# Attention probability transposes and mask-splits handled two units at a time in both blocks

A Trainium2 kernel in raw Bass, reviewed for correctness before it was run.

## The reference

~~~python
import jax, jax.numpy as jnp
from jax import lax
import numpy as np
D_MODEL = 1024
BATCH = 1
SEQ = 512
DEPTH = 1
GRID_W = 64
NA_WIDTH = D_MODEL // 2
NA_HEADS = 8
NA_HEAD_DIM = NA_WIDTH // NA_HEADS
WIN_ROWS_MAX = 8
WIN_COLS = 16
POOL_WIDTH = D_MODEL - NA_WIDTH
POOL_WINDOWS = (2, 4, 8, 16)
POOL_GROUPS = len(POOL_WINDOWS)
POOL_GROUP_DIM = POOL_WIDTH // POOL_GROUPS
MIX_WIDTH = NA_WIDTH + POOL_WIDTH
IN_WIDTH = 3 * NA_WIDTH + POOL_WIDTH
D_FF = -(-8 * D_MODEL // (3 * 256)) * 256
EPS = 1e-6
def rms_norm(x, g):
    xf = x.astype(jnp.float32)
    y = xf * lax.rsqrt(jnp.mean(xf * xf, axis=-1, keepdims=True) + EPS)
    return (y * g.astype(jnp.float32)).astype(x.dtype)
def neighbourhood_attention(q, k, v, rpb):
    B, T, H, Dh = q.shape
    rows = T // GRID_W
    wr = min(WIN_ROWS_MAX, rows)
    q = q.reshape(B, rows, GRID_W, H, Dh)
    k = k.reshape(B, rows, GRID_W, H, Dh)
    v = v.reshape(B, rows, GRID_W, H, Dh)
    row_start = jnp.clip(jnp.arange(rows) - wr // 2, 0, rows - wr)
    cols = jnp.arange(GRID_W)
    col_idx = jnp.clip(cols - WIN_COLS // 2, 0, GRID_W - WIN_COLS)[:, None] + jnp.arange(WIN_COLS)
    col_rel = col_idx - cols[:, None] + (WIN_COLS - 1)
    rpb_cols = rpb.astype(jnp.float32)[:, :, col_rel]
    scale = Dh ** -0.5
    def one_row(r):
        rs = row_start[r]
        kb = lax.dynamic_slice_in_dim(k, rs, wr, axis=1)
        vb = lax.dynamic_slice_in_dim(v, rs, wr, axis=1)
        kg = kb[:, :, col_idx]
        vg = vb[:, :, col_idx]
        qr = lax.dynamic_index_in_dim(q, r, axis=1, keepdims=False)
        row_rel = rs + jnp.arange(wr) - r + (WIN_ROWS_MAX - 1)
        bias = jnp.transpose(rpb_cols[:, row_rel], (0, 2, 1, 3))
        s = jnp.einsum('bqhd,bwqkhd->bhqwk', qr, kg,
                       preferred_element_type=jnp.float32) * scale + bias[None]
        p = jax.nn.softmax(s.reshape(B, H, GRID_W, wr * WIN_COLS), axis=-1)
        p = p.reshape(B, H, GRID_W, wr, WIN_COLS).astype(v.dtype)
        return jnp.einsum('bhqwk,bwqkhd->bqhd', p, vg)
    out = lax.map(one_row, jnp.arange(rows))
    return jnp.moveaxis(out, 0, 1).reshape(B, T, H * Dh)
def multiscale_pool(u, w_pool, pool_scale):
    B, T, C = u.shape
    uf = u.astype(jnp.float32)
    csum = jnp.concatenate([jnp.zeros((B, 1, C), jnp.float32), jnp.cumsum(uf, axis=1)], axis=1)
    t = jnp.arange(T)
    outs = []
    for g, w in enumerate(POOL_WINDOWS):
        sl = slice(g * POOL_GROUP_DIM, (g + 1) * POOL_GROUP_DIM)
        lo = jnp.clip(t - w // 2, 0, T)
        hi = jnp.clip(t + w // 2, 0, T)
        cg = csum[:, :, sl]
        mean = (cg[:, hi] - cg[:, lo]) / (hi - lo).astype(jnp.float32)[:, None]
        outs.append(mean - uf[:, :, sl])
    d = jnp.stack(outs, axis=2).astype(u.dtype)
    y = jnp.einsum('btgc,gcd->btgd', d, w_pool).reshape(B, T, C)
    return y * pool_scale
def first_inputs(seed: int = 0) -> dict:
    key = jax.random.key(seed)
    ks = jax.random.split(key, 14)
    f32 = jnp.float32
    nrm = lambda k, shape, fan_in: jax.random.normal(k, shape, f32) * fan_in ** -0.5
    gain = lambda k, shape: 1.0 + 0.02 * jax.random.normal(k, shape, f32)
    return {
        "x": jax.random.normal(ks[0], (BATCH, SEQ, D_MODEL), f32),
        "norm1_g": gain(ks[1], (DEPTH, D_MODEL)),
        "w_in": nrm(ks[2], (DEPTH, D_MODEL, IN_WIDTH), D_MODEL),
        "q_norm_g": gain(ks[3], (DEPTH, NA_HEAD_DIM)),
        "k_norm_g": gain(ks[4], (DEPTH, NA_HEAD_DIM)),
        "rpb": 0.1 * jax.random.normal(ks[5], (DEPTH, NA_HEADS, 2 * WIN_ROWS_MAX - 1, 2 * WIN_COLS - 1), f32),
        "w_pool": nrm(ks[6], (DEPTH, POOL_GROUPS, POOL_GROUP_DIM, POOL_GROUP_DIM), POOL_GROUP_DIM),
        "pool_scale": gain(ks[7], (DEPTH, POOL_WIDTH)),
        "w_out": nrm(ks[8], (DEPTH, MIX_WIDTH, D_MODEL), MIX_WIDTH),
        "norm2_g": gain(ks[9], (DEPTH, D_MODEL)),
        "w_gate": nrm(ks[10], (DEPTH, D_MODEL, D_FF), D_MODEL),
        "w_up": nrm(ks[11], (DEPTH, D_MODEL, D_FF), D_MODEL),
        "w_down": nrm(ks[12], (DEPTH, D_FF, D_MODEL), D_FF),
    }
def first_block(x, norm1_g, w_in, q_norm_g, k_norm_g, rpb, w_pool, pool_scale, w_out,
              norm2_g, w_gate, w_up, w_down):
    B, T, _ = x.shape
    for l in range(DEPTH):
        h = rms_norm(x, norm1_g[l])
        proj = h @ w_in[l]
        q = proj[..., :NA_WIDTH].reshape(B, T, NA_HEADS, NA_HEAD_DIM)
        k = proj[..., NA_WIDTH:2 * NA_WIDTH].reshape(B, T, NA_HEADS, NA_HEAD_DIM)
        v = proj[..., 2 * NA_WIDTH:3 * NA_WIDTH].reshape(B, T, NA_HEADS, NA_HEAD_DIM)
        u = proj[..., 3 * NA_WIDTH:]
        q = rms_norm(q, q_norm_g[l])
        k = rms_norm(k, k_norm_g[l])
        a = neighbourhood_attention(q, k, v, rpb[l])
        p = multiscale_pool(u, w_pool[l], pool_scale[l])
        x = x + jnp.concatenate([a, p], axis=-1) @ w_out[l]
        h2 = rms_norm(x, norm2_g[l])
        x = x + (jax.nn.silu(h2 @ w_gate[l]) * (h2 @ w_up[l])) @ w_down[l]
    return x
HEAD_DIM = 64
N_HEADS = 8
N_KV_HEADS = 2
GROUP = N_HEADS // N_KV_HEADS
WINDOW = 128
BLOCK = 128
ATTN_SCALE = HEAD_DIM ** -0.5
ATTN_WIDTH = N_HEADS * HEAD_DIM
KV_WIDTH = N_KV_HEADS * HEAD_DIM
CONV_GROUPS = 8
CONV_WIDTH = CONV_GROUPS * 64
CONV_K = 3
IN_WIDTH_2 = ATTN_WIDTH + 2 * KV_WIDTH + 3 * CONV_WIDTH + 2 * D_MODEL
D_FF_2 = 2816
FFN_CONV_K = 3
NORM_EPS = 1e-5
def rms_norm_2(x, g):
    xf = x.astype(jnp.float32)
    y = xf * lax.rsqrt(jnp.mean(xf * xf, axis=-1, keepdims=True) + NORM_EPS)
    return (y * g.astype(jnp.float32)).astype(x.dtype)
def causal_depthwise_conv(x, w):
    k_width, ch = w.shape
    return lax.conv_general_dilated(
        x, w[:, None, :].astype(x.dtype), window_strides=(1,), padding=((k_width - 1, 0),),
        dimension_numbers=("NWC", "WIO", "NWC"), feature_group_count=ch)
def sliding_window_attention(q, k, v, sinks):
    b, s, _ = q.shape
    nb = s // BLOCK
    q = q.reshape(b, nb, BLOCK, N_KV_HEADS, GROUP, HEAD_DIM)
    k = k.reshape(b, nb, BLOCK, N_KV_HEADS, HEAD_DIM)
    v = v.reshape(b, nb, BLOCK, N_KV_HEADS, HEAD_DIM)
    def with_prev(t):
        prev = jnp.pad(t, ((0, 0), (1, 0), (0, 0), (0, 0), (0, 0)))[:, :-1]
        return jnp.concatenate([prev, t], axis=2)
    kw, vw = with_prev(k), with_prev(v)
    scores = jnp.einsum("bnqhgd,bnkhd->bnhgqk", q, kw).astype(jnp.float32) * ATTN_SCALE
    qi = jnp.arange(BLOCK)[:, None]
    kj = jnp.arange(2 * BLOCK)[None, :]
    dist = qi + BLOCK - kj
    band = (dist >= 0) & (dist < WINDOW)
    real = (jnp.arange(nb)[:, None, None] > 0) | (kj[None] >= BLOCK)
    mask = band[None] & real
    scores = jnp.where(mask[None, :, None, None], scores, -jnp.inf)
    sink = jnp.broadcast_to(sinks.astype(jnp.float32).reshape(1, 1, N_KV_HEADS, GROUP, 1, 1),
                            scores.shape[:-1] + (1,))
    probs = jax.nn.softmax(jnp.concatenate([scores, sink], axis=-1), axis=-1)[..., :-1]
    out = jnp.einsum("bnhgqk,bnkhd->bnqhgd", probs.astype(v.dtype), vw)
    return out.reshape(b, s, ATTN_WIDTH)
def second_inputs(seed: int = 0) -> dict:
    key = jax.random.key(seed)
    ks = jax.random.split(key, 16)
    f32 = jnp.float32
    def nrm(k, shape, scale):
        return jax.random.normal(k, shape, f32) * scale
    return {
        "x": nrm(ks[0], (BATCH, SEQ, D_MODEL), 1.0),
        "mix_norm": 1.0 + nrm(ks[1], (DEPTH, D_MODEL), 0.02),
        "w_in": nrm(ks[2], (DEPTH, D_MODEL, IN_WIDTH_2), D_MODEL ** -0.5),
        "b_in": nrm(ks[3], (DEPTH, IN_WIDTH_2), 0.02),
        "sinks": nrm(ks[4], (DEPTH, N_HEADS), 0.5),
        "conv_w": nrm(ks[5], (DEPTH, CONV_K, CONV_WIDTH), CONV_K ** -0.5),
        "w_attn_branch": nrm(ks[6], (DEPTH, ATTN_WIDTH, D_MODEL), ATTN_WIDTH ** -0.5),
        "w_conv_branch": nrm(ks[7], (DEPTH, CONV_WIDTH, D_MODEL), CONV_WIDTH ** -0.5),
        "w_out": nrm(ks[8], (DEPTH, D_MODEL, D_MODEL), D_MODEL ** -0.5),
        "ffn_norm": 1.0 + nrm(ks[9], (DEPTH, D_MODEL), 0.02),
        "w_up": nrm(ks[10], (DEPTH, D_MODEL, 2 * D_FF_2), D_MODEL ** -0.5),
        "ffn_conv_w": nrm(ks[11], (DEPTH, FFN_CONV_K, 2 * D_FF_2), FFN_CONV_K ** -0.5),
        "w_down": nrm(ks[12], (DEPTH, D_FF_2, D_MODEL), D_FF_2 ** -0.5),
        "final_norm": 1.0 + nrm(ks[13], (D_MODEL,), 0.02),
    }
def second_block(x, mix_norm, w_in, b_in, sinks, conv_w, w_attn_branch, w_conv_branch, w_out,
              ffn_norm, w_up, ffn_conv_w, w_down, final_norm):
    h = x
    splits = np.cumsum([ATTN_WIDTH, KV_WIDTH, KV_WIDTH, CONV_WIDTH, CONV_WIDTH, CONV_WIDTH, D_MODEL])
    for l in range(DEPTH):
        xn = rms_norm_2(h, mix_norm[l])
        proj = jnp.einsum("bsd,dp->bsp", xn, w_in[l]) + b_in[l]
        q, k, v, cb, cc, cx, ga, gc = jnp.split(proj, splits, axis=-1)
        attn = sliding_window_attention(q, k, v, sinks[l])
        conv = cb * causal_depthwise_conv(cc * cx, conv_w[l])
        merged = (jax.nn.sigmoid(ga) * jnp.einsum("bsc,cd->bsd", attn, w_attn_branch[l])
                  + jax.nn.sigmoid(gc) * jnp.einsum("bsc,cd->bsd", conv, w_conv_branch[l]))
        h = h + jnp.einsum("bsd,de->bse", merged, w_out[l])
        hn = rms_norm_2(h, ffn_norm[l])
        up = causal_depthwise_conv(jnp.einsum("bsd,df->bsf", hn, w_up[l]), ffn_conv_w[l])
        gate, val = jnp.split(up, 2, axis=-1)
        h = h + jnp.einsum("bsf,fd->bsd", jax.nn.silu(gate) * val, w_down[l])
    return rms_norm_2(h, final_norm)
def setup_inputs(seed=0):
    out = dict(first_inputs(seed))
    for name, value in second_inputs(seed + 1).items():
        if name != "x":
            out[name + "_2"] = value
    return out
def reference(
    x, norm1_g, w_in, q_norm_g, k_norm_g, rpb, w_pool, pool_scale, w_out, norm2_g, w_gate, w_up,
    w_down, mix_norm_2, w_in_2, b_in_2, sinks_2, conv_w_2, w_attn_branch_2, w_conv_branch_2,
    w_out_2, ffn_norm_2, w_up_2, ffn_conv_w_2, w_down_2, final_norm_2,
):
    x = first_block(
        x, norm1_g, w_in, q_norm_g, k_norm_g, rpb, w_pool, pool_scale, w_out, norm2_g, w_gate,
        w_up, w_down,
    )
    return second_block(
        x, mix_norm_2, w_in_2, b_in_2, sinks_2, conv_w_2, w_attn_branch_2, w_conv_branch_2,
        w_out_2, ffn_norm_2, w_up_2, ffn_conv_w_2, w_down_2, final_norm_2,
    )
_drawn_inputs = setup_inputs
def setup_inputs(seed=0):
    import zlib
    import numpy as np
    out = dict(_drawn_inputs(seed))
    spreads = {}
    factors = {'norm1_g': 3.579,
     'q_norm_g': 8.0,
     'k_norm_g': 8.0,
     'rpb': 5.164,
     'pool_scale': 4.05,
     'norm2_g': 3.542,
     'mix_norm_2': 3.828,
     'b_in_2': 3.375,
     'sinks_2': 64.0,
     'ffn_norm_2': 23.24,
     'final_norm_2': 7.721}
    for name, (base, spread) in spreads.items():
        noise = np.random.default_rng([zlib.crc32(name.encode()), seed]).standard_normal(out[name].shape)
        drawn = base * np.exp(spread * noise) if base else spread * noise
        out[name] = __import__('jax').numpy.asarray(drawn.astype(out[name].dtype))
    for name, factor in factors.items():
        out[name] = (out[name] * factor).astype(out[name].dtype)
    return out
~~~

## The kernel before

This version passed the check below.

Parts that the change does not touch are left out, as marked.

~~~python
from contextlib import ExitStack
import concourse.bass as bass
from concourse import mybir
ALU = mybir.AluOpType
ACT = mybir.ActivationFunctionType
F32 = mybir.dt.float32
F32R = mybir.dt.float32r
AX_X = mybir.AxisListType.X
P = 128
MASKED = -1e30
def two_blocks(
    nc, x, norm1_g, w_in, q_norm_g, k_norm_g, rpb, w_pool, pool_scale, w_out, norm2_g, w_gate, w_up,
    w_down, mix_norm_2, w_in_2, b_in_2, sinks_2, conv_w_2, w_attn_branch_2, w_conv_branch_2,
    w_out_2, ffn_norm_2, w_up_2, ffn_conv_w_2, w_down_2, final_norm_2, out,
):
    T, D = x.shape[1], x.shape[2]
    KC = D // P
    NT = T // P
    F = w_gate.shape[2]
    FC = F // P
    assert (T, D, F, w_up_2.shape[2]) == (512, 1024, 2816, 2 * F)
    HALF = KC * P
    GROUPS = [(g, min(KC, FC - g)) for g in range(0, FC, KC)]
    HEADS, HD = 8, 64
    GRID = 64
    ROWS = T // GRID
    RB, CB = rpb.shape[2], rpb.shape[3]
    UNITS = 16
    QUARTERS = 4
    QC = KC // QUARTERS
# ... lines 31 to 33 left out
    FFN_PANELS = FC + len(GROUPS) * D // 256
# ... lines 35 to 38 left out
    PANELS = FFN2 + FFN_PANELS
    with ExitStack() as ctx:
        def sb(name, shape, dt=F32):
            return ctx.enter_context(nc.sbuf_tensor(name, shape, dt))
        def sem(name):
            return ctx.enter_context(nc.semaphore(name))
        ps = ctx.enter_context(nc.psum_tensor("ps", [P, 8, 512], F32))
# ... lines 46 to 56 left out
        sq = sb("sq", [P, 2, T])
        ident = sb("ident", [P, P])
        ones = sb("ones", [P, P])
        ones_r = sb("ones_r", [P, P], F32R)
        eps = sb("eps", [P, 3])
        w_pool_sb = sb("w_pool_sb", [P, 4, P])
        inv_edge = sb("inv_edge", [P, 4, 2, 8])
        mask1 = sb("mask1", [P, 6, P])
        mask2 = sb("mask2", [P, 5, P])
        sink = sb("sink", [P, HEADS])
        neg_sink = sb("neg_sink", [P, HEADS])
# ... lines 68 to 85 left out
        V_ROWS = [0, 0, 0]
# ... lines 87 to 97 left out
        Q_ROW = V_ROWS[0]
        V_ROWS[0] += 2
        taps = ffn_conv_w_2[0].rearrange("t (r c) -> t r c", c=P)
        FR = 2 * FC
# ... lines 102 to 104 left out
        NV = sum(V_ROWS)
# ... lines 106 to 113 left out
        bias_late = mid[:, 8192:9216].rearrange("p (h c) -> p h c", h=HEADS)
        p1 = mid[:, 10240:11264].rearrange("p (b s) -> p b s", b=4)
        pt1 = mid[:, 11264:12288].rearrange("p (b s) -> p b s", b=2)
        PAD = 8
        U = T + 2 * PAD
# ... lines 119 to 122 left out
        BR = 256
        BIAS_ROWS = [(c, 0, (ROWS - 1) * CB + 24) if c < 8 else (c, 8, (ROWS - 1) * CB + 23) for c in range(16)]
# ... lines 125 to 133 left out
        v2_t = mid[:, 3584:4096]
        p2 = mid[:, 4096:5120].rearrange("p (b s) -> p b s", b=4)
        pt2 = mid[:, 5120:6144].rearrange("p (b s) -> p b s", b=2)
        cb = mid[:, 6144:8192].rearrange("p (a t) -> p a t", a=4)
        cc = mid[:, 8192:10240].rearrange("p (a t) -> p a t", a=4)
        CZ = T + 4
# ... lines 140 to 206 left out
        inv_ready = sem("inv_ready")
        probs_ready = sem("probs_ready")
        probs_turned = sem("probs_turned")
        pt_ready = sem("pt_ready")
        pv_done = sem("pv_done")
        heads_hi = sem("heads_hi")
# ... lines 213 to 252 left out
        WARM_FIRST, WARM_NEXT = 6, 4
# ... lines 254 to 269 left out
        SPAN = UNITS + 3
# ... lines 271 to 276 left out
        QK = [("qk"[c % 2], c // 2) for c in range(8)]
        HALF_QK = len(QK) // 2
# ... lines 279 to 295 left out
        Q_TAKE_AT, K_TAKE_AT, SUMS_QK_AT, ROOTS_AT, INVERT_AT = 1, 3, 4, 5, 5
        SPREAD_AT, NORM_AT = {6: (4, 5), 8: (6, 7)}, {7: (4, 5), 9: (6, 7)}
        V_TURN_AT, V_TAKE_AT = {7: (2, 3)}, 6
        V_COPY_AT = {8: (2, 3)}
        SUMS_AT = {8: (0, (0,)), 9: (1, (0, 1)), 11: (2, (0,)), 12: (2, (1, 2)),
                   13: (3, (0,)), 14: (3, (1, 2)), 15: (3, (3,))}
        MEANS_AT, POOL_AT = {9: 0, 10: 1, 13: 2, 16: 3}, {10: 0, 11: 1, 14: 2, 17: 3}
        OUT1_AT = {13: 0, 14: 4, 15: 1, 16: 5, 17: 2, 18: 6}
        AFTER = 2
        BESIDE2 = beside(IN2 + 4, 5, SPAN) + [[] for _ in range(AFTER)]
        IN2_ORDER = (0, 1, 2, 3, 5, 7, 6, 8, 4)
        CONV_PART = {IN2 + 3: (0, 0), IN2 + 4: (1, 0), IN2 + 5: (2, 0),
                     IN2 + 6: (1, 1), IN2 + 7: (2, 1), IN2 + 8: (0, 1)}
        def ends(part):
            return [u for u, steps in enumerate(BESIDE2) for n, m, k in steps
                    if CONV_PART[n][0] == part and k == KC - 2]
        CX_END, CB_END = ends(2), [0, 0] + ends(0)
        CONV_AT = [(x + 1, x + 2, max(x + 3, y + 1), max(x + 3, y + 1) + 1) for x, y in zip(CX_END, CB_END)]
        def probs(p, u):
            return p[:, u % 4, :]
        def unit1(u):
            return 2 * (u // 4) + u % 2, ((3, 0), (1, 2))[u // 2 % 2]
        def keys1(b):
            return (b - 1, b) if b else (0, 3)
        def unit2(u):
            return 2 * (u // 4) + u % 2, ((0, 1), (2, 3))[u // 2 % 2]
        assert (PANELS - 1) % 2 == 0
        LAST = PANELS - D // 256
        def y_bank(t, half):
            return ps[:, 4 * (1 - half) + t, :]
        def y_half(half):
            return slice(512 * half, 512 * half + 512)
        Y_PARTS = ((0, slice(0, 512)), (1, slice(0, 256)), (1, slice(256, 512)))
        def inner(ap):
            return ap.rearrange("p (w x) -> p w x", x=GRID)[:, :, 8:56].rearrange("p w (b c) -> p b w c", c=16)
        def border(ap):
            return ap.rearrange("p (w e c) -> p w e c", e=8, c=8)[:, :, 0:8:7, :]
        def rows_up(ap, dim):
            dims = [list(d) for d in ap.ap]
# ... lines 335 to 341 left out
        def by_chunk(ap):
            return ap.rearrange("p (w j c) -> p j w c", j=4, c=16)
        earlier = mask1[:, 0:2, :].bitcast(mybir.dt.int32)
        before = mask2[:, 2, :].bitcast(mybir.dt.int32)
        def repeated(ap, count):
            return bass.AP(ap.tensor, ap.offset, [list(ap.ap[0]), [0, count], list(ap.ap[-1])])
        block = ctx.enter_context(nc.Block())
        @block.sync
        def _(sp):
# ... lines 351 to 420 left out
            for t in range(NT):
                for half, done in enumerate((y_act, y_vec)):
                    if t == NT - 1 and half == 0:
                        continue
                    sp.wait_ge(done, t + 1)
# ... lines 426 to 429 left out
        def _(pool):
# ... lines 431 to 433 left out
            def low_part(n, s):
                for m in range(2):
                    pool.wait_ge(w_hi_ready, 2 * n + m + 1)
                    c = slice(m * HALF, (m + 1) * HALF)
                    pool.tensor_tensor(w_lo[:, s, c], w_stage[:, s, c], low_of(w_hi[:, s, c]),
                                       ALU.subtract).then_inc(w_lo_ready, 1)
            pool.memset(ident[:, :], 0.0).then_inc(const_step, 1)
            pool.wait_ge(const_step, 1)
            select(ident[:, :], ident[:, :], 0, [[-1, P]], 1, ALU.not_equal, 1.0).then_inc(const_step, 1)
            pool.memset(eps[:, 0:1], 1e-6)
            pool.memset(eps[:, 1:2], 1e-5)
            pool.memset(ones[:, :], 1.0)
            pool.memset(low_of(ones_r[:, :]), 1.0).then_inc(const_step, 1)
            pool.memset(bias_in[:, :, :], 0.0).then_inc(bias_cleared, 1)
            pool.memset(mask1[:, :, :], 1.0).then_inc(mask1_step, 1)
            pool.wait_ge(mask1_step, 1)
            select(mask1[:, 0, :].rearrange("p (w k) -> p w k", k=16),
                   mask1[:, 0, :].rearrange("p (w k) -> p w k", k=16),
                   ROWS - 1, [[0, ROWS], [ROWS, 16]], -1, fill=0.0)
            select(mask1[:, 1, :], mask1[:, 1, :], P // 2 - 1, [[0, P]], -1, fill=0.0).then_inc(mask1_step, 1)
            for q in range(QUARTERS):
                last = q == QUARTERS - 1
# ... lines 456 to 481 left out
            for g in range(4):
# ... lines 483 to 488 left out
                for i in range(9 - w, 8):
                    pool.memset(inv_edge[:, g, 1, i:i + 1], 1.0 / (w + 8 - i))
            pool.memset(mask2[:, 0:2, :], 0.0)
            pool.memset(mask2[:, 2:5, :], 1.0).then_inc(edge_ready, 1)
            pool.wait_ge(edge_ready, 1)
            select(mask2[:, 1, :], mask2[:, 1, :], 0, [[-1, P]], 1)
            select(mask2[:, 2, :], mask2[:, 2, :], -1, [[1, P]], -1, fill=0.0)
            select(mask2[:, 3, :], mask2[:, 3, :], 0, [[1, P]], -1, fill=0.0)
            select(mask2[:, 4, :], mask2[:, 4, :], -1, [[-1, P]], 1, fill=0.0).then_inc(mask_ready, 1)
            low_part(5, 1)
            with pool.Fori(3, PANELS // 2) as i:
# ... lines 500 to 503 left out
        def _(act):
# ... lines 505 to 578 left out
            def exps(u, p):
                act.wait_ge(scores_read, u + 1)
                for i in range(2):
                    q = probs(p, u)[:, i * P:(i + 1) * P]
                    act.activation(q, q, ACT.Exp, scale=-1.0, bias=neg_max[:, u % 2, i:i + 1],
                                   accum_out=exp_sum[:, u % 2, i:i + 1]).then_inc(exp_done, 1)
            def normalise(u, p):
                act.wait_ge(inv_ready, u + 1)
                for i in range(2):
                    q = probs(p, u)[:, i * P:(i + 1) * P]
                    ins = act.activation(q, q, ACT.Copy, scale=inv_sum[:, u % 2, i:i + 1])
                ins.then_inc(probs_ready, 1)
            for u in range(SPAN):
                if u < UNITS:
                    exps(u, p1)
                if 1 <= u <= UNITS:
                    normalise(u - 1, p1)
                if u == Q_TAKE_AT:
                    for c in (4, 6):
# ... lines 598 to 603 left out
                if u == ROOTS_AT + 1:
                    root_high(1)
                if u >= 6 and u % 4 == 2:
                    a = (u - 6) // 4
                    act.wait_ge(pv_done, 4 * a + 4)
# ... lines 609 to 659 left out
            update_norm(OUT1, 1, "norm2")
            ffn(FFN1, 1, False)
            def add_bias(ap, n, m, b):
                act.wait_ge(evacuated, 2 * n + m + 1)
# ... lines 664 to 671 left out
            for u in range(SPAN + AFTER):
                g = UNITS + u
                if u < UNITS:
                    exps(g, p2)
                    act.activation(exp_sink[:, g % 2, :], neg_max[:, g % 2, :], ACT.Exp,
                                   bias=sink[:, unit2(u)[0]:unit2(u)[0] + 1]).then_inc(sink_done, 1)
                if 1 <= u <= UNITS:
                    normalise(g - 1, p2)
                if u >= 6 and u % 4 == 2:
                    a = (u - 6) // 4
                    act.wait_ge(pv_done, UNITS + 4 * a + 4)
# ... lines 683 to 754 left out
        def _(dve):
# ... lines 756 to 810 left out
            for t in range(NT):
                dve.wait_ge(x_squared, t + 1)
                dve.tensor_scalar(sq_sum[:, t * P:(t + 1) * P], ident[:, :], x_sq[:, t:t + 1], None,
                                  ALU.mult).then_inc(sq_added, 1)
            norm_factor(0)
# ... lines 816 to 866 left out
            def merged_scores(u, bs, p, tables, factor, bound):
                own = ps[:, 4 + u % 2, :].rearrange("p (i s c) -> p i s c", i=2, s=2)
                first = 1 if u >= UNITS and bs[0] == 0 else 0
                if u >= UNITS:
                    taken = repeated(before, 2 - first)
                elif 0 in bs:
                    taken = earlier
                else:
                    taken = repeated(earlier[:, 0, :], 2)
                dve.copy_predicated(own[:, first:2, 1, :], taken, own[:, first:2, 0, :]).then_inc(scores_merged, 1)
                dve.wait_ge(scores_merged, u + 1)
                for i, table in enumerate(tables):
                    ins = dve.tensor_tensor_reduce(
                        out=probs(p, u)[:, i * P:(i + 1) * P], in0=own[:, i, 1, :],
                        in1=table, scale=-factor, scalar=bound, op0=ALU.add, op1=ALU.min,
                        accum_out=neg_max[:, u % 2, i:i + 1])
                ins.then_inc(scores_read, 1)
            def split_turned(u, pt, masks, apart):
                dve.wait_ge(probs_turned, u + 1)
                if u >= 2:
                    dve.wait_ge(pv_done, u - 1)
                turned = ps[:, 6, 0:256]
                dve.tensor_tensor(
                    pt[:, u % 2, :].rearrange("p (s i c) -> p s i c", s=2, i=2),
                    bass.AP(turned.tensor, turned.offset, [list(turned.ap[0]), [0, 2], [P, 2], [1, P]]),
                    masks if apart else
                    bass.AP(masks.tensor, masks.offset, [list(masks.ap[0]), list(masks.ap[1]), [0, 2], list(masks.ap[3])]),
                    ALU.mult).then_inc(pt_ready, 1)
            for c in (0, 2):
                q_take(c)
            for c in (1, 3):
                k_take(c)
            v_take(2, 0)
            dve.wait_ge(vec_turned, 1)
            dve.tensor_copy(vec[:, KC:NV], ps[:, 5, KC:NV]).then_inc(vec_ready, 1)
            dve.tensor_copy(mask1[:, 2, :], ps[:, 5, 256:256 + P]).then_inc(mask1_turned, 1)
            dve.wait_ge(mask1_turned, 1)
            dve.tensor_scalar(mask1[:, 4, :], mask1[:, 2, :], -1.0, 1.0, ALU.mult, ALU.add).then_inc(mask1_ready, 1)
            dve.wait_ge(mask1_ready, 1)
            dve.wait_ge(mask1_step, 2)
# ... lines 907 to 947 left out
            for u in range(SPAN + 1):
                if u < UNITS:
                    h, bs = unit1(u)
                    dve.wait_ge(scores_done, u + 1)
                    if u >= 4:
                        dve.wait_ge(probs_turned, u - 3)
                    merged_scores(u, bs, p1, [bias[:, h, int(b == 0), :] for b in bs], 1.0, -4 * MASKED)
                if 1 <= u <= UNITS:
                    inverse_sums(u - 1)
                if u == 1:
                    v_turn(1)
                for a in V_COPY_AT.get(u, ()):
                    v_copy(a)
                if u == min(SUMS_AT):
                    dve.memset(u_pad[:, :, 0:PAD], 0.0)
                    dve.memset(u_pad[:, :, PAD + T:U], 0.0).then_inc(pads_cleared, 1)
                    dve.wait_ge(pads_cleared, 1)
                    dve.wait_ge(edge_ready, 1)
                if u >= 7 and u % 4 == 3:
                    a = (u - 7) // 4
                    dve.wait_ge(heads_hi, a + 1)
                    dve.tensor_tensor(inner(chunk(g_lo, a)), inner_q(ps[:, 7, :]),
                                      inner(low_of(chunk(g_hi, a))), ALU.subtract)
                    dve.tensor_tensor(border(chunk(g_lo, a)), border_q(ps[:, 7, :]),
                                      border(low_of(chunk(g_hi, a))), ALU.subtract).then_inc(heads_ready, 1)
                for v in ((0, 1) if u == 3 else (u - 2,) if 3 < u < UNITS + 2 else ()):
                    split_turned(v, pt1, mask1[:, 2:6, :].rearrange("p (s i) c -> p s i c", s=2), 0 in unit1(v)[1])
                if u == INVERT_AT:
                    qk_invert(1)
                for c in NORM_AT.get(u, ()):
                    qk_norm(c)
                if u == Q_TAKE_AT:
                    for c in (4, 6):
                        q_take(c)
                if u == K_TAKE_AT:
                    for c in (5, 7):
                        k_take(c)
                if u == V_TAKE_AT:
                    dve.memset(sq_sum[:, :], 0.0).then_inc(sum_cleared, 1)
                    for m in range(2):
                        v_take(5, m)
                    root_low(1)
                if u in MEANS_AT:
                    pool_means(MEANS_AT[u])
                if u in SUMS_AT:
                    pool_sums(*SUMS_AT[u])
                if u - 1 in POOL_AT:
                    g = POOL_AT[u - 1]
                    dve.wait_ge(pool_hi, g + 1)
                    dve.scalar_tensor_tensor(chunk(g_lo, 4 + g), ps[:, g, :], col("pool", g),
                                             low_of(chunk(g_hi, 4 + g)), ALU.mult, ALU.subtract)\
                       .then_inc(pool_ready, 1)
            dve.tensor_scalar(neg_sink[:, :], sink[:, :], -1.0, None, ALU.mult).then_inc(sink_ready, 1)
            dve.wait_ge(sink_ready, 1)
            def update(n, e, par, m):
                dve.wait_ge(mm_done, 2 * n + e + 1)
                dve.tensor_tensor(chunk(xT, m), chunk(xT, m), bank(par, e), ALU.add).then_inc(evacuated, 1)
            def update_norm(n0, r, gain):
                with dve.Fori(0, 2) as i:
                    for j in range(2):
                        n = n0 + 2 * i + j
                        for e in range(2):
# ... lines 1010 to 1057 left out
            update_norm(OUT1, 1, "norm2")
            ffn(FFN1, 1, False)
            norm_factor(2)
            dve.memset(cz[:, :, 0:2], 0.0).then_inc(pads_cleared, 1)
# ... lines 1062 to 1093 left out
                else:
                    dve.wait_ge(conv_hi, c + 1)
                    dve.wait_ge(conv_gated, c + 1)
                    dve.tensor_tensor(chunk(g_lo, 4 + c), y, low_of(chunk(g_hi, 4 + c)), ALU.subtract)\
                       .then_inc(conv_ready, 1)
            for u in range(SPAN + AFTER):
                g = UNITS + u
                if u < UNITS:
                    h, bs = unit2(u)
                    dve.wait_ge(scores_done, g + 1)
                    dve.wait_ge(probs_turned, g - 3)
                    merged_scores(g, bs, p2, [mask2[:, int(b == 0), :] for b in bs], HD ** -0.5,
                                  neg_sink[:, h:h + 1])
                if 1 <= u <= UNITS:
                    inverse_sums(g - 1)
                if 2 <= u < UNITS + 2:
                    split_turned(g - 2, pt2, mask2[:, 3:5, :].rearrange("p (s i) c -> p s i c", i=1), False)
                if u >= 6 and u % 4 == 2:
                    a = (u - 6) // 4
                    dve.wait_ge(heads_hi, 4 + a + 1)
                    dve.tensor_tensor(chunk(g_lo, a), ps[:, 7, :], low_of(chunk(g_hi, a)), ALU.subtract)\
                       .then_inc(heads_ready, 1)
                for c, at in enumerate(CONV_AT):
                    if u in at:
                        conv_stage(c, at.index(u))
                for n, m, k in BESIDE2[u]:
                    if k == KC - 2:
                        part, half = CONV_PART[n]
                        take_in(n, m, n, (cb[:, 2 * half + m, :], cc[:, 2 * half + m, :], cx[:, m, :])[part])
            def take_branches(n, par):
                for e in range(2):
                    dve.wait_ge(mm_done, 2 * n + e + 1)
                    dve.tensor_copy(branch[:, e, :], bank(par, e)).then_inc(evacuated, 1)
            def take_gates(n, par):
                for e in range(2):
                    take_in(n, e, par, gates[:, e, :])
            def merge(m):
                for e in range(2):
                    dve.wait_ge(gate_done, 2 * m + e + 1)
                    dve.tensor_tensor(branch[:, e, :], branch[:, e, :], gates[:, e, :], ALU.mult).then_inc(mix_step, 1)
                dve.wait_ge(mix_step, 3 * m + 2)
                dve.tensor_tensor(chunk(merged, m), branch[:, 0, :], branch[:, 1, :], ALU.add).then_inc(mix_step, 1)
                dve.wait_ge(mix_step, 3 * m + 3)
            def merged_low(m):
                dve.wait_ge(merged_hi, m + 1)
# ... lines 1139 to 1192 left out
        def _(pe):
            def step(par, blocks, k, operands, first, last, banks=None):
                for m in blocks:
# ... lines 1196 to 1198 left out
                    for i, (a, b) in enumerate(((wh, x_hi), (wh, x_lo), (wl, x_hi))):
                        ins = pe.matmul(bank(par if banks is None else banks, m), a, b,
                                        start=first and i == 0, stop=last and i == 2)
                    if last:
                        ins.then_inc(mm_done, 1)
# ... lines 1204 to 1209 left out
            H, G = of(h_hi, h_lo), of(g_hi, g_lo)
# ... lines 1211 to 1222 left out
            def norm_sum(r):
                if r:
                    pe.wait_ge(sum_low, r)
                    pe.matmul(ps[:, 4, :], ones_r[:, :], sum_parts[0], start=True, stop=False)
                    pe.matmul(ps[:, 4, :], ones_r[:, :], sum_parts[1], start=False, stop=True).then_inc(norm_summed, 1)
                else:
                    pe.wait_ge(sq_added, squares_before(1))
# ... lines 1230 to 1232 left out
            pe.wait_ge(norm1_landed, 16)
            pe.transpose(ps[:, 5, 0:KC], vec_rows[0:KC, 0, :], ident[0:KC, 0:KC]).then_inc(norm1_turned, 1)
            def turn_x(m):
                if m >= 4:
                    pe.wait_ge(h_ready, m - 3)
                for t in range(NT):
                    if m % QC == 0 and t == 0:
                        pe.wait_ge(x_landed[m // QC], 16)
                    ins = pe.transpose(ps[:, m % 4, t * P:(t + 1) * P], x_in[:, t, m * P:(m + 1) * P], ident[:, :])
                ins.then_inc(x_turned, 1)
            for m in range(QC):
# ... lines 1244 to 1258 left out
            def turn_v(a):
                pe.wait_ge(evacuated, 2 * 5 + a % 2 + 1)
                for j in range(4):
                    ins = pe.transpose(v_bank(a)[:, j * P:(j + 1) * P], v_t[:, a % 2, j * P:(j + 1) * P], ident[:, :])
                ins.then_inc(v_turned, 1)
            def block(n, m):
# ... lines 1265 to 1267 left out
            def first_high(k, m):
                pe.wait_ge(x_scaled, k + 1)
                pe.wait_ge(first_hi, m + 1)
                w = slice(m * HALF + k * P, m * HALF + (k + 1) * P)
                pe.matmul(bank(-1, m), w_hi[:, 0, w], h_hi[:, k * T:(k + 1) * T], start=k == 0, stop=False)
            def first_low(k, m):
                pe.wait_ge(h_ready, k + 1)
                w = slice(m * HALF + k * P, m * HALF + (k + 1) * P)
                pe.matmul(bank(-1, m), w_hi[:, 0, w], h_lo[:, k * T:(k + 1) * T], start=False, stop=False)
                pe.matmul(bank(-1, m), w_lo[:, 0, w], h_hi[:, k * T:(k + 1) * T], start=False, stop=False)
            first_high(0, 0)
            for m in range(QC, 2 * QC):
# ... lines 1280 to 1289 left out
            for q in range(1, QUARTERS):
# ... lines 1291 to 1295 left out
                for k in range(QC * q, QC * q + QC):
                    pe.wait_ge(h_ready, k + 1)
                    step(0, (0, 1), k, H, False, k == KC - 1, banks=-1)
                    if k == QC:
                        for m in range(3 * QC, 4 * QC):
# ... lines 1301 to 1305 left out
                    norm_sum(0)
            block(1, 1)
            block(2, 0)
            pe.wait_ge(vec_landed, 16 * (len(vec_loads) + 4))
            at = 0
            for tile, rows in enumerate(V_ROWS):
                pe.transpose(ps[:, 5, at:at + rows], vec_rows[0:rows, tile, :], ident[0:rows, 0:rows])
                at += rows
            pe.wait_ge(mask1_step, 2)
            pe.transpose(ps[:, 5, 256:256 + P], mask1[:, 0, :], ident[:, :]).then_inc(vec_turned, 1)
            qk_sums(0)
            block(2, 1)
            pe.wait_ge(vec_ready, 1)
            spread(range(HALF_QK))
            block(3, 0)
            def turn_probs(u, p):
                pe.wait_ge(probs_ready, u + 1)
                if u:
                    pe.wait_ge(pt_ready, u)
                for j in range(2):
                    ins = pe.transpose(ps[:, 6, j * P:(j + 1) * P], probs(p, u)[:, j * P:(j + 1) * P], ident[:, :])
                ins.then_inc(probs_turned, 1)
            def score_pair(u, unit, queries, keys):
                for i in range(2):
                    for e in range(2):
                        h, bs = unit((u + e) % UNITS)
                        r = slice(HD * e, HD * e + HD)
                        b = bs[i]
                        ins = pe.matmul(ps[:, 4 + e, i * 256:(i + 1) * 256], queries(r, h, b), keys(r, h, b),
                                        start=True, stop=True)
                        if i == 1:
                            ins.then_inc(scores_done, 1)
            def value_pair(u, unit, parts):
                pe.wait_ge(pt_ready, u + 2)
                if u % 4 == 0 and u:
                    pe.wait_ge(heads_ready, u // 4)
                bs = unit(u % UNITS)[1]
                for i, b in enumerate(bs):
                    for at, (cols, values, turned, start, stop) in enumerate(parts(i, b)):
                        for e in range(2):
                            h = unit((u + e) % UNITS)[0]
                            ins = pe.matmul(ps[HD * e:HD * e + HD, 7, cols], values(h), turned(e),
                                            start=start, stop=stop)
                            if i == 1 and at == len(parts(i, b)) - 1:
                                ins.then_inc(pv_done, 1)
            def parts1(i, b):
                def of_chunk(j):
                    return lambda h: v1[:, j, h * HD:(h + 1) * HD]
                if b:
                    c = slice(b * P, (b + 1) * P)
                    return [(c, of_chunk(b - 1), lambda e: pt1[:, e, i * P:(i + 1) * P], True, False),
                            (c, of_chunk(b), lambda e: pt1[:, e, 256 + i * P:256 + (i + 1) * P], False, True)]
                return [(slice(0, HD), of_chunk(0), lambda e: pt1[:, e, i * P:i * P + HD], True, True),
                        (slice(HD, P), of_chunk(3), lambda e: pt1[:, e, i * P + HD:(i + 1) * P], True, True)]
            def parts2(i, b):
                def of_tile(j):
                    return lambda h: v2[:, j, h // 4 * HD:(h // 4 + 1) * HD]
                c = slice(b * P, (b + 1) * P)
                own = (c, of_tile(b), lambda e: pt2[:, e, i * P:(i + 1) * P], True, b == 0)
                if b == 0:
                    return [own]
                return [own, (c, of_tile(b - 1), lambda e: pt2[:, e, 256 + i * P:256 + (i + 1) * P], False, True)]
            def beside_unit(steps):
                for n, m, k in steps:
# ... lines 1370 to 1375 left out
            def out1_beside(u):
                if u in OUT1_AT:
# ... lines 1378 to 1382 left out
                    if u == min(OUT1_AT):
                        pe.wait_ge(pool_ready, 2)
                        for m in range(2):
                            open_block(OUT1, m)
                    step(0, (0, 1), k, G, u == min(OUT1_AT), False)
            def keys_of1(r, h, b):
                keys = by_chunk(k1[r, h // 2, :])
# ... lines 1390 to 1397 left out
            pe.wait_ge(pool_w_landed, 16)
            for u in range(0, SPAN + 1, 2):
                if u < UNITS:
                    if u:
                        pe.wait_ge(scores_read, u)
                    if u == SUMS_QK_AT + 2:
                        pe.wait_ge(qk_rooted, 2)
                    if u in (2, 4):
                        pe.wait_ge(qk_ready, HALF_QK)
                    if u - 2 in SPREAD_AT:
                        pe.wait_ge(qk_ready, SPREAD_AT[u - 2][-1] + 1)
                    score_pair(u, unit1, lambda r, h, b: q1[r, h // 2, b * P:(b + 1) * P], keys_of1)
                if u >= 4:
                    pe.wait_ge(v_ready, 2 if u - 4 < UNITS // 2 else 4)
                    value_pair(u - 4, unit1, parts1)
                if 4 <= u < UNITS + 2:
                    turn_probs(u - 2, p1)
                beside_unit(BESIDE1[u] if u < SPAN else [])
                for a in V_TURN_AT.get(u, ()):
                    turn_v(a)
                if u == SUMS_QK_AT:
                    pe.wait_ge(scores_read, u + 2)
                    qk_sums(1)
                out1_beside(u)
                if u == 2:
                    turn_probs(0, p1)
                    turn_probs(1, p1)
                pool_matmul(u)
                if 4 <= u < UNITS + 2:
                    turn_probs(u - 1, p1)
                if u in SPREAD_AT:
                    pe.wait_ge(scores_read, u + 2)
                    spread(SPREAD_AT[u])
                if u + 1 < SPAN:
                    beside_unit(BESIDE1[u + 1])
                    for a in V_TURN_AT.get(u + 1, ()):
                        turn_v(a)
                    out1_beside(u + 1)
                if u + 1 < SPAN:
                    pool_matmul(u + 1)
            def panels(n0, pairs, operands, order=None, first=0):
                order = list(order or range(KC))
                with pe.Fori(first, pairs) as i:
                    for j in range(2):
                        panel(n0 + 2 * i + j, n0 + j, operands, order=order)
            pe.wait_ge(pool_ready, 4)
            step(0, (0, 1), 7, G, False, False)
            pe.wait_ge(heads_ready, 4)
            step(0, (0, 1), 3, G, False, True)
            panel(OUT1 + 1, 1, G)
            panels(OUT1, 2, G, first=1)
# ... lines 1449 to 1476 left out
                        keys = k2[r, 0 if h // 4 == h % 2 else 1, :]
                        c = slice(i * 256 if b else i * 256 + P, (i + 1) * 256)
                        ins = pe.matmul(ps[:, 4 + e, c], q2[r, h // 2, b * P:(b + 1) * P],
                                        keys[:, max(b - 1, 0) * P:(b + 1) * P], start=True, stop=True)
                        if i == 1:
                            ins.then_inc(scores_done, 1)
            for u in range(0, SPAN + 1, 2):
                g = UNITS + u
                if u < UNITS:
                    pe.wait_ge(scores_read, g)
                    score_pair2(u)
                if u == 2:
                    pe.wait_ge(v_ready, 5)
                if u >= 4:
                    value_pair(g - 4, unit2, parts2)
                if 2 <= u < UNITS + 2:
                    turn_probs(g - 2, p2)
                beside_unit(BESIDE2[u])
                if 2 <= u < UNITS + 2:
                    turn_probs(g - 1, p2)
                beside_unit(BESIDE2[u + 1])
            def branches(n, par):
                for m in range(2):
                    if static(n):
                        pe.wait_ge((heads_ready, conv_ready)[m], (8, 4)[m])
                    open_block(n, m)
                    for k in range(4):
                        step(par % 2, [m], k, lambda m, k: G(m, 4 * m + k), k == 0, k == 3)
            panel(MIX2, MIX2, H)
            branches(MIX2 + 1, MIX2 + 1)
            with pe.Fori(1, KC) as i:
                branches(MIX2 + 2 * i, MIX2)
                panel(MIX2 + 2 * i + 1, MIX2 + 1, H)
            panel(OUT2, OUT2, G, merged_ready)
            panel(OUT2 + 1, OUT2 + 1, G)
            panels(OUT2, 2, G, first=1)
            ffn(FFN2, 3, FC)
            def turn_y(t):
                for k in range(4, KC):
                    c = slice((k - 4) * P, (k - 3) * P)
                    pe.matmul(y_bank(t, 1)[:, c], xT[:, k * T + t * P:k * T + (t + 1) * P], ident[:, :],
                              is_transpose=True, start=k == 4, stop=False)
            def y_step(j, t, k, stop):
                o = y_bank(t, j // 2)[:, j % 2 * 256:j % 2 * 256 + 256].rearrange("p (m c) -> p m c", m=2)
# ... lines 1521 to 1523 left out
                for i, (a, b) in enumerate(((x_hi, wh), (x_hi, wl), (x_lo, wh))):
                    ins = pe.matmul(o, a, b, start=j == 0 and k == 0 and i == 0, stop=stop and i == 2,
                                    skip_group_check=j == 3)
                return ins
            NF = GROUPS[-1][1]
            F_DONE = FC + GROUPS[-1][0]
            pe.wait_ge(w_lo_ready, 2 * LAST + 2)
            for k in range(NF):
# ... lines 1532 to 1536 left out
                for t in range(NT):
                    ins = y_step(0, t, k, False)
            ins.then_inc(mm_done, 2)
            for j in range(1, D // 256):
                pe.wait_ge(w_lo_ready, 2 * (LAST + j) + 2)
                for t in range(NT):
                    if j == 3:
                        pe.wait_ge(y_squared[1], t + 1)
                    for k in range(NF):
                        ins = y_step(j, t, k, j > 0 and k == NF - 1)
                    ins.then_inc(y_part[j - 1], 1)
_INS = ["x", "norm1_g", "w_in", "q_norm_g", "k_norm_g", "rpb", "w_pool", "pool_scale", "w_out", "norm2_g",
# ... lines 1549 to 1551 left out
def kernel(**inputs):
    import numpy as np
    import concourse.bacc as bacc
    from concourse.bass_utils import run_bass_kernel_spmd
    nc = bacc.Bacc("TRN2", target_bir_lowering=False, num_devices=1)
    arrays, args = {}, []
    for name in _INS:
        a = np.ascontiguousarray(inputs[name])
        arrays["in_" + name] = a
        args.append(nc.dram_tensor("in_" + name, a.shape, mybir.dt.from_np(a.dtype), kind="ExternalInput").ap())
    shape = inputs["x"].shape
    args.append(nc.dram_tensor("out_0", shape, F32, kind="ExternalOutput").ap())
# ... lines 1564 to 1567 left out
~~~

## The change

The change transposes attention probabilities in pairs of units. `turn_pair` puts unit `u` in columns 0–255 of PSUM bank 6 and unit `u + 1` in columns 256–511, so TensorE no longer stops between the two units for VectorE to empty the bank. VectorE then runs `split_turned` for both units late in each odd trip from 3 to 17, after most of its other work. TensorE can also run the projection steps before the transposes while ScalarE finishes normalising. The unused helper `keys1` is dropped.

~~~diff
--- before.py
+++ after.py
@@ -314,10 +314,8 @@
         def probs(p, u):
             return p[:, u % 4, :]
         def unit1(u):
             return 2 * (u // 4) + u % 2, ((3, 0), (1, 2))[u // 2 % 2]
-        def keys1(b):
-            return (b - 1, b) if b else (0, 3)
         def unit2(u):
             return 2 * (u // 4) + u % 2, ((0, 1), (2, 3))[u // 2 % 2]
         assert (PANELS - 1) % 2 == 0
         LAST = PANELS - D // 256
@@ -884,9 +882,9 @@
             def split_turned(u, pt, masks, apart):
                 dve.wait_ge(probs_turned, u + 1)
                 if u >= 2:
                     dve.wait_ge(pv_done, u - 1)
-                turned = ps[:, 6, 0:256]
+                turned = ps[:, 6, u % 2 * 256:u % 2 * 256 + 256]
                 dve.tensor_tensor(
                     pt[:, u % 2, :].rearrange("p (s i c) -> p s i c", s=2, i=2),
                     bass.AP(turned.tensor, turned.offset, [list(turned.ap[0]), [0, 2], [P, 2], [1, P]]),
                     masks if apart else
@@ -969,10 +967,8 @@
                     dve.tensor_tensor(inner(chunk(g_lo, a)), inner_q(ps[:, 7, :]),
                                       inner(low_of(chunk(g_hi, a))), ALU.subtract)
                     dve.tensor_tensor(border(chunk(g_lo, a)), border_q(ps[:, 7, :]),
                                       border(low_of(chunk(g_hi, a))), ALU.subtract).then_inc(heads_ready, 1)
-                for v in ((0, 1) if u == 3 else (u - 2,) if 3 < u < UNITS + 2 else ()):
-                    split_turned(v, pt1, mask1[:, 2:6, :].rearrange("p (s i) c -> p s i c", s=2), 0 in unit1(v)[1])
                 if u == INVERT_AT:
                     qk_invert(1)
                 for c in NORM_AT.get(u, ()):
                     qk_norm(c)
@@ -990,8 +986,11 @@
                 if u in MEANS_AT:
                     pool_means(MEANS_AT[u])
                 if u in SUMS_AT:
                     pool_sums(*SUMS_AT[u])
+                if 3 <= u < UNITS + 2 and u % 2:
+                    for v in (u - 3, u - 2):
+                        split_turned(v, pt1, mask1[:, 2:6, :].rearrange("p (s i) c -> p s i c", s=2), 0 in unit1(v)[1])
                 if u - 1 in POOL_AT:
                     g = POOL_AT[u - 1]
                     dve.wait_ge(pool_hi, g + 1)
                     dve.scalar_tensor_tensor(chunk(g_lo, 4 + g), ps[:, g, :], col("pool", g),
@@ -1105,10 +1104,8 @@
                     merged_scores(g, bs, p2, [mask2[:, int(b == 0), :] for b in bs], HD ** -0.5,
                                   neg_sink[:, h:h + 1])
                 if 1 <= u <= UNITS:
                     inverse_sums(g - 1)
-                if 2 <= u < UNITS + 2:
-                    split_turned(g - 2, pt2, mask2[:, 3:5, :].rearrange("p (s i) c -> p s i c", i=1), False)
                 if u >= 6 and u % 4 == 2:
                     a = (u - 6) // 4
                     dve.wait_ge(heads_hi, 4 + a + 1)
                     dve.tensor_tensor(chunk(g_lo, a), ps[:, 7, :], low_of(chunk(g_hi, a)), ALU.subtract)\
@@ -1119,8 +1116,11 @@
                 for n, m, k in BESIDE2[u]:
                     if k == KC - 2:
                         part, half = CONV_PART[n]
                         take_in(n, m, n, (cb[:, 2 * half + m, :], cc[:, 2 * half + m, :], cx[:, m, :])[part])
+                if 3 <= u < UNITS + 2 and u % 2:
+                    for v in (g - 3, g - 2):
+                        split_turned(v, pt2, mask2[:, 3:5, :].rearrange("p (s i) c -> p s i c", i=1), False)
             def take_branches(n, par):
                 for e in range(2):
                     dve.wait_ge(mm_done, 2 * n + e + 1)
                     dve.tensor_copy(branch[:, e, :], bank(par, e)).then_inc(evacuated, 1)
@@ -1317,15 +1317,16 @@
             block(2, 1)
             pe.wait_ge(vec_ready, 1)
             spread(range(HALF_QK))
             block(3, 0)
-            def turn_probs(u, p):
-                pe.wait_ge(probs_ready, u + 1)
-                if u:
-                    pe.wait_ge(pt_ready, u)
-                for j in range(2):
-                    ins = pe.transpose(ps[:, 6, j * P:(j + 1) * P], probs(p, u)[:, j * P:(j + 1) * P], ident[:, :])
-                ins.then_inc(probs_turned, 1)
+            def turn_pair(u, p):
+                pe.wait_ge(probs_ready, u + 2)
+                pe.wait_ge(pt_ready, u)
+                for e in range(2):
+                    for i in range(2):
+                        ins = pe.transpose(ps[:, 6, e * 256 + i * P:e * 256 + (i + 1) * P],
+                                           probs(p, u + e)[:, i * P:(i + 1) * P], ident[:, :])
+                    ins.then_inc(probs_turned, 1)
             def score_pair(u, unit, queries, keys):
                 for i in range(2):
                     for e in range(2):
                         h, bs = unit((u + e) % UNITS)
@@ -1409,23 +1410,18 @@
                     score_pair(u, unit1, lambda r, h, b: q1[r, h // 2, b * P:(b + 1) * P], keys_of1)
                 if u >= 4:
                     pe.wait_ge(v_ready, 2 if u - 4 < UNITS // 2 else 4)
                     value_pair(u - 4, unit1, parts1)
-                if 4 <= u < UNITS + 2:
-                    turn_probs(u - 2, p1)
                 beside_unit(BESIDE1[u] if u < SPAN else [])
+                if 2 <= u < UNITS + 2:
+                    turn_pair(u - 2, p1)
                 for a in V_TURN_AT.get(u, ()):
                     turn_v(a)
                 if u == SUMS_QK_AT:
                     pe.wait_ge(scores_read, u + 2)
                     qk_sums(1)
                 out1_beside(u)
-                if u == 2:
-                    turn_probs(0, p1)
-                    turn_probs(1, p1)
                 pool_matmul(u)
-                if 4 <= u < UNITS + 2:
-                    turn_probs(u - 1, p1)
                 if u in SPREAD_AT:
                     pe.wait_ge(scores_read, u + 2)
                     spread(SPREAD_AT[u])
                 if u + 1 < SPAN:
@@ -1488,13 +1484,11 @@
                 if u == 2:
                     pe.wait_ge(v_ready, 5)
                 if u >= 4:
                     value_pair(g - 4, unit2, parts2)
-                if 2 <= u < UNITS + 2:
-                    turn_probs(g - 2, p2)
                 beside_unit(BESIDE2[u])
                 if 2 <= u < UNITS + 2:
-                    turn_probs(g - 1, p2)
+                    turn_pair(g - 2, p2)
                 beside_unit(BESIDE2[u + 1])
             def branches(n, par):
                 for m in range(2):
                     if static(n):
~~~

## The check

The check is the build for the chip, then a run in the instruction-level simulator with its race detector on. The run must end, and the outputs must be finite and agree with the reference within bounds. The ways it can end:

A. it passes
B. a data race: two accesses to the same memory (SBUF, PSUM or DRAM) that nothing orders, a PSUM bank conflict among them
C. a semaphore race: a wait that different increments can meet, or an increment or clear that is not ordered with a wait and can change what the wait sees
D. deadlock or hang: instructions wait on each other for ever, whether the build finds the cycle, the simulator stops, or the run times out
E. NaN or inf turns up in an output or on the way
F. wrong values: finite, but they differ from the reference by more than the check allows
G. a read of memory that was never written or still holds another tile's data, or an access out of bounds
H. the build refuses the kernel: no space, an operand or instruction that the hardware rules do not allow, or a check of the builder such as low-precision accumulation
I. the chip stops the program with an error

## The review, before the run

**Bank 6, within one pair (least trusted).** TensorE writes four transposes. `ins.then_inc(probs_turned, 1)` sits inside `for e in range(2)`, so the count reaches u+1 once the first unit's two transposes finish. The second unit's two transposes, to columns 256–511 of the same bank, are still to come.

VectorE's `split_turned(u)` waits only for `dve.wait_ge(probs_turned, u + 1)` and then reads columns 0–255 of that bank on all 128 partitions. The bytes are disjoint, but the bank and all four quadrants are shared. The Trainium skill's PSUM page says such a pair collides whatever the columns, so ordering must be by bank × quadrant.

Does anything else order the two?
- `dve.wait_ge(pv_done, u - 1)` is met by `value_pair`, which TensorE issues before `turn_pair`.
- On some trips VectorE first waits for later TensorE work. `qk_norm` on trips 7 and 9 needs `spread`, and some block 2 `take_in` calls need matmuls issued after the turn.
- Trip 17 of block 1 has no such wait. `merged_scores` and `inverse_sums` are finished, 17 is not in `MEANS_AT` or `SUMS_AT`, and 17 % 4 is 1. VectorE goes straight to `split_turned(14)`, waiting for `probs_turned >= 15`. TensorE's writes for unit 15 are unordered with that read.

The old `turn_probs` waited for `pt_ready >= u` before every unit, so one unit at a time owned the bank. The tail of the kernel keeps the same rule. Before `y_step` writes columns 256–511 of a bank whose columns 0–255 are being squared, it has `pe.wait_ge(y_squared[1], t + 1)`. The new pair has no equivalent.

**Bank 6, between pairs: safe.** `pe.wait_ge(pt_ready, u)` covers every earlier split. The first pair of block 2 waits for 16, which is all of block 1.

**Deadlock: none found.** On even trip u, TensorE needs `scores_read >= u`, `pt_ready >= u-2` and `probs_ready >= u`.
- VectorE's odd trip u-1 leaves `pt_ready` at u-1-1 = u-2.
- `probs_ready = u` needs `inverse_sums(u-1)` on VectorE trip u, which comes before the split of trip u+1.
- That split needs `probs_turned >= u` and `pv_done >= u-2`, both produced on TensorE trip u.
- Moving `beside_unit` ahead of the turn likely adds no cycle, because the VectorE work that the turn waits for is on trips u-1 and u, before the split of trip u+1.
- `heads_hi` and `heads_ready` close as before: `pv_done` 4 comes on TensorE trip 6, and `heads_ready` 1 on VectorE trip 7 for TensorE trip 8.

**Counts.** `turn_pair` runs for u = 2…16, which is 8 pairs and 16 increments per block. Splits run on odd trips 3…17, also 16. The last `value_pair(14)` waits for `pt_ready` 16 and gets it. Block 2 ends at 32.

**`probs` buffers.** The four slots are rewritten after `probs_turned >= u-3`, so unit u-4 has been read. Safe.

**`pt1` and `pt2`.** The slot is u % 2. The wait `pv_done >= u-1` means unit u-2 has been consumed. Safe.

**Semaphores.** `probs_turned` is raised only by TensorE and `pt_ready` only by VectorE. No aliasing found.

**Shapes and values.** The slice `u % 2 * 256` matches the write offset `e * 256`, because pairs begin at even units. The access pattern `[0,2],[P,2],[1,P]` stays within its 256 columns, and the masks are unchanged. No unwritten column is read.

**Build.** All visible calls of `turn_probs` are replaced. `keys1` has no visible user. A hidden one is a small risk.

Chances: A 0.18, B 0.72, C 0.01, D 0.03, E 0.01, F 0.02, G 0.01, H 0.02, I 0.00.

Forecast: B

## The result

The version failed with a data race.

~~~text
PsumBankConflict: PSUM bank conflict (core 0): DVE READ(ps) and the earlier PE WRITE(ps) both use PSUM bank 6, partitions 0-31, and nothing orders them: the earlier instruction is PE instruction #312 and engine DVE is only synchronized with PE instructions through #310. Two engines may not access one 2048-byte PSUM bank within the same 32-partition quadrant at the same time, reads included and whether or not their bytes overlap (here partitions 0-127 on PE and 0-127 on DVE): the bank is one single-ported RAM per partition and the hardware does not arbitrate. On trn2 the NEFF runs to completion and NRT reports TRAINIUM_NC_ERROR_TYPE_PSUM_COLLISION (NRT_EXEC_COMPLETED_WITH_ERR, code 1004), a colliding read can return corrupted data and a colliding Activation or DVE write is mostly dropped; measured for every pairing of a PE write, an Activation read or write and a DVE read or write in one block, clean across quadrants and across banks. Order the two with a semaphore wait, or put them on different banks. (neuron-cc's scheduler fences such pairs, in a pass concourse does not run; Tile serializes the accesses to each PSUM bank.)
Prior Instruction I-5744 :  PE Matmult out=[dt.float32@ps_set+3456:[[4096, 128], [1, 128]]] in=[dt.float32@ident_set:[[128, 128], [1, 128]], dt.float32@mid_set+10624:[[14400, 128], [1, 128]]] start_tensor_calc=True stop_tensor_calc=True is_transpose=True tile_size=(128, 128) tile_position=(0, 0)  update:S[probs_turned]++1
Current Instruction I-3227 : DVE TensorTensor wait:S[probs_turned]>=1 out=[dt.float32@mid_set+11264:[[14400, 128], [1, 512]]] in=[dt.float32@ps_set+3072:[[4096, 128], [0, 2], [1, 256]], dt.float32@mask1_set+256:[[768, 128], [1, 512]]] op=AluOpType.mult  update:S[pt_ready]++1
~~~

## The repair

A later version passed the same check. Against the failing version:

~~~diff
--- before.py
+++ after.py
@@ -874,19 +874,19 @@
                 dve.copy_predicated(own[:, first:2, 1, :], taken, own[:, first:2, 0, :]).then_inc(scores_merged, 1)
                 dve.wait_ge(scores_merged, u + 1)
                 for i, table in enumerate(tables):
                     ins = dve.tensor_tensor_reduce(
                         out=probs(p, u)[:, i * P:(i + 1) * P], in0=own[:, i, 1, :],
                         in1=table, scale=-factor, scalar=bound, op0=ALU.add, op1=ALU.min,
                         accum_out=neg_max[:, u % 2, i:i + 1])
                 ins.then_inc(scores_read, 1)
             def split_turned(u, pt, masks, apart):
-                dve.wait_ge(probs_turned, u + 1)
+                dve.wait_ge(probs_turned, u // 2 * 2 + 2)
                 if u >= 2:
                     dve.wait_ge(pv_done, u - 1)
                 turned = ps[:, 6, u % 2 * 256:u % 2 * 256 + 256]
                 dve.tensor_tensor(
                     pt[:, u % 2, :].rearrange("p (s i c) -> p s i c", s=2, i=2),
                     bass.AP(turned.tensor, turned.offset, [list(turned.ap[0]), [0, 2], [P, 2], [1, P]]),
                     masks if apart else
                     bass.AP(masks.tensor, masks.offset, [list(masks.ap[0]), list(masks.ap[1]), [0, 2], list(masks.ap[3])]),
                     ALU.mult).then_inc(pt_ready, 1)
~~~

## Why

The failing change gives the two units of a pair different columns of PSUM bank 6 but still signals them one at a time. In `turn_pair`, `ins.then_inc(probs_turned, 1)` stands inside `for e in range(2)`. The count therefore rises by one after the first two transposes, with two more writes to the bank to come.

On VectorE, `split_turned` still waits with `dve.wait_ge(probs_turned, u + 1)`. For an even unit that is met halfway through the pair.

The tool message shows the first pair.

- The reader has `wait:S[probs_turned]>=1` and reads `ps_set+3072`. Since 6 × 512 = 3072, this is bank 6 from column 0: `split_turned(0)`, the first split of VectorE's trip 3 (v = u - 3 = 0).
- The writer's output is `ps_set+3456`, which is 3072 + 256 + 128. That is `e` = 1, `i` = 1. Its input, `mid_set+10624`, is 10240 + 256 + 128, so unit 1 of `p1`, second half. It is the fourth transpose of the pair, the one that brings `probs_turned` to 2.
- VectorE is synchronised with TensorE through #310, and the writer is #312. If the four transposes have consecutive numbers, #310 is the second one, which brings the count to 1, and #311 and #312 are unit 1's.

The columns read (0–255) and the columns written (384–511) share no byte. They share the bank and all four quadrants, and the check treats that as a conflict.

The waits printed for VectorE's trip 3 do not help. `merged_scores(3)` follows `scores_done` at 4, which `score_pair` raises before `turn_pair` in TensorE's trip 2. Its wait on `probs_turned` starts only at trip 4. The bodies of `inverse_sums` and `k_take`, also called on trip 3, are left out, but the tool says synchronisation reaches no further than #310.

Before the change, `turn_probs(u)` had `pe.wait_ge(pt_ready, u)` before its first transpose for every unit after the first, so TensorE never wrote unit 1 until unit 0 had been split. `turn_pair` makes that wait once per pair, and nothing replaced it within the pair.

The repair is one line: `dve.wait_ge(probs_turned, u // 2 * 2 + 2)`. Units 0 and 1 both wait for 2, units 14 and 15 for 16, units 16 and 17 for 18. Each split now follows the last transpose of its pair. The Trainium skill's TensorE page says matmuls complete in program order, so the last increment covers all four. For odd units the value is the old `u + 1`, so only the even splits change.

This is a cure, because it adds the missing order. It adds no cycle: both waits of `turn_pair` stand before its first transpose, so once the first unit's count arrives, the second needs nothing from VectorE. The next pair stays ordered by `pe.wait_ge(pt_ready, u)`.

The repair leaves the rest of the change alone: the moved splits, `beside_unit` ahead of the transposes, the column offsets and the removal of `keys1`. As the repaired version passes, none of these fails the check by itself.

The evidence does not settle how many other even units would also have been reported, since only the first conflict is shown. Raising `probs_turned` by 2 on the last transpose alone would also order the two, but is not run.

## On a chip

Harm on a chip is possible: the Trainium skill's PSUM page reports that a TensorE write overlapping a VectorE read in one bank and quadrant raises `PSUM_COLLISION` even on disjoint columns, and that colliding reads mostly get wrong data. Whether the two overlap in time in this kernel is not shown, as there is no chip run.

## The review in hindsight

The review was right in both cause and letter. The deciding step was noting that the increment sits inside `for e in range(2)` and then judging the two accesses by bank and quadrant instead of by byte: "The bytes are disjoint, but the bank and all four quadrants are shared." Comparing this with the old per-unit `pt_ready` wait showed which order had been lost.

Its witness differs from the tool's. It argued the race from trip 17 of block 1, while the tool stopped at the very first pair, on trip 3. That trip could have been examined as well: `scores_done` at 4 is raised before `turn_pair`, and the `probs_turned` wait in front of `merged_scores` begins only at trip 4. The waits inside `inverse_sums` and `k_take`, whose bodies are left out, would have remained open. The forecast did not depend on this.

## What to carry to other kernels

When one PSUM bank is divided by columns between two work items so that an engine can fill both without stopping, the consumer of the first must wait for the last write to the bank. Distinct columns do not separate two engines: for each pair of accesses that shares a bank and a 32-partition quadrant, ask which wait orders them. After batching a producer, go over every consumer wait that still counts single items and ask which writes to the same bank are still to come when it is met.
